# A change to a kernel

A Trainium2 kernel in raw Bass. Each change is traced through the code before it is run; then its result is given, and at the end why.

## The inputs

From the reference program:

~~~python
D_MODEL = 1024
BATCH = 1
SEQ = 512
DEPTH = 1
DEC_BATCH = 8
DEC_SEQ = 16
PAST_LEN = 256
CHUNK = 64
D_A = 512
A_GROUPS = 4
A_GROUP_DIM = D_A // A_GROUPS
GMLP_CHUNK = 128
D_B = 512
B_HEADS = 8
B_HEAD_DIM = D_B // B_HEADS
CONV_WIDTH = 4
LRU_C = 8.0
D_IN = 2 * D_A + 2 * D_B
D_MIX = D_A + D_B
PEER_HEADS = 8
N_KEYS = 128
N_EXPERTS = N_KEYS * N_KEYS
D_KEY = 256
D_HALF = D_KEY // 2
PEER_TOPK = 16
PEER_BLOCK = 128
EPS = 1e-6
kernel_name = "hybrid_gmlp_rglru_peer_stream_step"
_drawn_inputs = setup_inputs
def setup_inputs(seed: int = 0) -> dict:
    key = jax.random.key(seed)
    ks = jax.random.split(key, 32)
    f32 = jnp.float32
    nrm = lambda k, shape, s: jax.random.normal(k, shape, f32) * s
    gain = lambda k, shape: 1.0 + 0.01 * jax.random.normal(k, shape, f32)
    a0 = jax.random.uniform(ks[13], (DEPTH, D_B), f32, 0.9, 0.999) ** (1.0 / LRU_C)
    lam = jnp.log(a0) - jnp.log1p(-a0)
    return {
        "x_prompt": jax.random.normal(ks[0], (BATCH, SEQ, D_MODEL), f32),
        "x_sample": jax.random.normal(ks[1], (DEC_BATCH, DEC_SEQ, D_MODEL), f32),
        "state_conv": jax.random.normal(ks[2], (DEPTH, DEC_BATCH, CONV_WIDTH - 1, D_B), f32),
        "state_lru": 0.5 * jax.random.normal(ks[3], (DEPTH, DEC_BATCH, D_B), f32),
        "g_mix": gain(ks[4], (DEPTH, D_MODEL)),
        "w_in": nrm(ks[5], (DEPTH, D_MODEL, D_IN), D_MODEL ** -0.5),
        "g_v": gain(ks[6], (DEPTH, D_A)),
        "w_s": nrm(ks[7], (DEPTH, A_GROUPS, GMLP_CHUNK, GMLP_CHUNK), GMLP_CHUNK ** -0.5),
        "b_s": 1.0 + 0.1 * jax.random.normal(ks[8], (DEPTH, A_GROUPS, GMLP_CHUNK), f32),
        "conv_w": nrm(ks[9], (DEPTH, CONV_WIDTH, D_B), CONV_WIDTH ** -0.5),
        "conv_b": nrm(ks[10], (DEPTH, D_B), 0.02),
        "w_a": nrm(ks[11], (DEPTH, B_HEADS, B_HEAD_DIM, B_HEAD_DIM), B_HEAD_DIM ** -0.5),
        "b_a": nrm(ks[12], (DEPTH, D_B), 0.02),
        "w_i": nrm(ks[14], (DEPTH, B_HEADS, B_HEAD_DIM, B_HEAD_DIM), B_HEAD_DIM ** -0.5),
        "b_i": nrm(ks[15], (DEPTH, D_B), 0.02),
        "lam": lam,
        "g_out_a": gain(ks[16], (DEPTH, D_A)),
        "g_out_b": gain(ks[17], (DEPTH, D_B)),
        "w_out": nrm(ks[18], (DEPTH, D_MIX, D_MODEL), D_MIX ** -0.5),
        "g_ffn": gain(ks[19], (DEPTH, D_MODEL)),
        "w_q": nrm(ks[20], (DEPTH, D_MODEL, PEER_HEADS * D_KEY), D_MODEL ** -0.5),
        "k_sub1": nrm(ks[21], (DEPTH, N_KEYS, D_HALF), D_HALF ** -0.5),
        "k_sub2": nrm(ks[22], (DEPTH, N_KEYS, D_HALF), D_HALF ** -0.5),
        "u_tab": nrm(ks[23], (DEPTH, N_EXPERTS, D_MODEL), D_MODEL ** -0.5),
        "v_tab": nrm(ks[24], (DEPTH, N_EXPERTS, D_MODEL), PEER_HEADS ** -0.5),
        "g_final": gain(ks[25], (D_MODEL,)),
    }
def setup_inputs(seed=0):
    import zlib
    import numpy as np
    out = dict(_drawn_inputs(seed))
    spreads = {}
    factors = {'g_mix': 10.779,
     'g_v': 30.24,
     'b_a': 7.835,
     'b_i': 6.561,
     'g_out_a': 30.649,
     'g_out_b': 31.888,
     'g_ffn': 25.224,
     'g_final': 174.883,
     'conv_b': 3.157}
    for name, (base, spread) in spreads.items():
        noise = np.random.default_rng([zlib.crc32(name.encode()), seed]).standard_normal(out[name].shape)
        drawn = base * np.exp(spread * noise) if base else spread * noise
        out[name] = __import__('jax').numpy.asarray(drawn.astype(out[name].dtype))
    for name, factor in factors.items():
        out[name] = (out[name] * factor).astype(out[name].dtype)
    return out
~~~

## The kernel

This version passes the check below. Parts that the changes do not touch are left out, as marked.

~~~python
from contextlib import ExitStack
import concourse.bass as bass
from concourse import mybir
F32 = mybir.dt.float32
I32 = mybir.dt.int32
U32 = mybir.dt.uint32
ALU = mybir.AluOpType
ACT = mybir.ActivationFunctionType
AX_X = mybir.AxisListType.X
P = 128
D = 1024
DC = D // P
DH = 512
HC = DH // P
GROUPS = 4
TILES = 5
NB, NT = 8, 16
TAPS = 4
HIST = TAPS - 1
SEGS = NT + HIST
HEADS = 8
TOPK = 16
SLOTS = HEADS * TOPK
RING = 8
PAIRS = SLOTS // 2
CHOOSE_AT = [41 + 5 * (h // 2) + 2 * (h % 2) for h in range(HEADS - 1)] + [PAIRS - 1]
DIAGS = 4
PW = 256
PIECES = 12
NORMS = 9
EPS = 1e-6
LOWEST = -3.0e38
LRU_C = 8.0
COLS = {}
_at = 0
for _name, _n in (("g_mix", DC), ("g_a", HC), ("g_b", HC), ("conv_w", HC * TAPS), ("conv_b", HC), ("b_a", HC),
                  ("b_i", HC), ("lam", HC), ("bs_prompt", GROUPS), ("bs_sample", GROUPS)):
    COLS[_name] = (_at, _at + _n)
    _at += _n
NCOLS = _at
class When:
    def __init__(self, offset, reg=None):
        self.offset, self.reg = offset, reg
    def __call__(self, per, k):
        fixed = self.offset * per + k
        return fixed if self.reg is None else self.reg * per + fixed
class Steps:
    def __init__(self, eng, own, held):
        self.eng, self.own, self.held = eng, own, held
        self.per, self.count, self.last = 0, 0, None
    def after(self):
        if self.last is not None:
            self.eng.wait_ge(*self.last)
    def after_held(self):
        self.after()
        self.eng.sem_inc(self.held, 1)
    def step(self, ins, n):
        self.count += 1
        ins.then_inc(self.own, 1)
        self.last = (self.own, n(self.per, self.count))
    def gives(self, ins, sem, value):
        ins.then_inc(sem, 1)
        self.last = (sem, value)
def hybrid_layer(nc, x_all, cols, conv_state, lru_state, w_in, w_out, w_q, ws_t, w_a, w_i, keys_t, rows, experts,
                 y_all, v_rows, state_sample, state_prompt):
    with ExitStack() as ctx:
        def sb(name, shape, dt=F32):
            return ctx.enter_context(nc.sbuf_tensor(name, [P] + shape, dt))
        def sem(name):
            return ctx.enter_context(nc.semaphore(name))
# ... lines 71 to 74 left out
        h2n = sb("h2n", [D])
        x1 = sb("x1", [D])
        h2 = sb("h2", [D])
# ... lines 78 to 83 left out
        xbuf = sb("xbuf", [HC, NB * SEGS])
        xc = sb("xc", [HC, P])
        hl = ug[:].rearrange("p (m t) -> p m t", m=HC)
        g_ffn = sb("g_ffn", [D])
        g_fin = sb("g_fin", [D])
        g_v = sb("g_v", [DH])
# ... lines 90 to 92 left out
        keys = sb("keys", [2, P])
        ident = sb("ident", [P])
        ones = sb("ones", [2])
        iota_i = sb("iota_i", [TOPK], I32)
        iota = sb("iota", [TOPK])
# ... lines 98 to 101 left out
        carry = sb("carry", [HC, NB])
        cin = sb("cin", [HC, NB])
        last = sb("last", [HC, NB * (HIST + 1)])
# ... lines 105 to 131 left out
        ws_s = ring[:, 0, 0:GROUPS * P].rearrange("p (g n) -> p g n", g=GROUPS)
        accY = ctx.enter_context(nc.psum_tensor("accY", [P, 2, 512], F32))
        ps = [ctx.enter_context(nc.psum_tensor(f"psF{i}", [P, 512], F32)) for i in range(4)]
        pt = ctx.enter_context(nc.psum_tensor("psT", [P, 2, 512], F32))
        par_in = sem("par_in")
        rows_in = sem("rows_in")
        wq_in = sem("wq_in")
        ws_in = sem("ws_in")
        wsp_in = sem("wsp_in")
        wab_in = sem("wab_in")
        st_in = sem("st_in")
# ... lines 143 to 145 left out
        pool_set = sem("pool_set")
        dve_set = sem("dve_set")
        act_set = sem("act_set")
        dve_step = sem("dve_step")
# ... lines 150 to 170 left out
        yb_done = sem("yb_done")
        ybsq_done = sem("ybsq_done")
        ybT_done = sem("ybT_done")
        ssqb_done = sem("ssqb_done")
        x1_done = sem("x1_done")
        h2_done = sem("h2_done")
        q_done = sem("q_done")
        qT_done = sem("qT_done")
        sc_done = sem("sc_done")
        best_done = sem("best_done")
        soft_done = sem("soft_done")
        idx_ready = sem("idx_ready")
        xn_free = sem("xn_free")
        gat = [sem(f"gathered{r}") for r in range(RING)]
        dots = sem("dots")
        egelu = sem("egelu")
        diags = sem("diags")
        vdone = sem("vdone")
        y_taken = sem("y_taken")
        y_sq = sem("y_sq")
        y_ready = sem("y_ready")
        y_out = sem("y_out")
        v_out = sem("v_out")
        st_ready = sem("st_ready")
        st_out = sem("st_out")
        block = ctx.enter_context(nc.Block())
        def col(name, j=0, n=1):
            a = COLS[name][0] + j
            return par[:, a:a + n]
        def many(name, width):
            a, b = COLS[name]
            return par[:, a:b].unsqueeze(2).to_broadcast([P, b - a, width])
        uses = [len(range(r, SLOTS, RING)) for r in range(RING)]
        w_in_v = w_in.rearrange("(c p) n -> p c n", p=P)
# ... lines 205 to 209 left out
        def _(sp):
            def load_front(n):
                if n.offset or n.reg is not None:
                    sp.wait_ge(xn_free, n(1, 0))
                sp.dma_start(xn[:], x_all[bass.ds(n(P, 0), P), :]).then_inc(x_in, 16)
            def load_piece(n, k):
                if k >= 2 or n.offset or n.reg is not None:
                    sp.wait_ge(piece_done, n(PIECES, k - 1))
                sp.dma_start(wbuf[:, k % 2], pieces[k]).then_inc(w_in_s[k % 2], 16)
            def store_y(m):
                sp.wait_ge(y_ready, m(1, 1))
                sp.dma_start(y_all[bass.ds(m(P, 0), P), :], x1[:]).then_inc(y_out, 16)
            first = When(0)
            load_front(first)
            sp.dma_start(par[:], cols).then_inc(par_in, 16)
            load_piece(first, 0)
            load_piece(first, 1)
            for k in range(2, 8):
                load_piece(first, k)
            sp.wait_ge(v_done, 1)
            sp.dma_start(v_rows, vg[:]).then_inc(v_out, 16)
            for k in range(8, PIECES):
                load_piece(first, k)
            sp.dma_start(wq[:], w_q.rearrange("(c p) n -> p c n", p=P)).then_inc(wq_in, 16)
            sp.wait_ge(st_ready, 1)
            sp.dma_start(state_sample, last[:].rearrange("p m s -> p (m s)")).then_inc(st_out, 16)
            with sp.Fori(0, TILES - 1) as i:
                n, m = When(1, i), When(0, i)
                load_front(n)
                for k in range(PIECES):
                    load_piece(n, k)
                store_y(m)
            sp.wait_ge(st_ready, TILES)
            sp.dma_start(state_prompt, last[:].rearrange("p m s -> p (m s)")).then_inc(st_out, 16)
            store_y(When(TILES - 1))
            sp.wait_ge(v_out, 16)
            sp.wait_ge(st_out, 32)
            sp.wait_ge(y_out, 16 * TILES)
        @block.gpsimd
        def _(pool):
            nc.gpsimd.memset(eps[:], EPS).then_inc(eps_set, 1)
            nc.gpsimd.memset(ws_s, 0.0).then_inc(pool_set, 1)
            nc.gpsimd.memset(wab[:], 0.0).then_inc(pool_set, 1)
            nc.gpsimd.memset(wib[:], 0.0).then_inc(pool_set, 1)
            pool.wait_ge(pool_set, 3)
            for b in range(NB):
                pool.dma_start(ws_s[b * NT:(b + 1) * NT, :, b * NT:(b + 1) * NT],
                               ws_t[0:NT, :, 0:NT]).then_inc(ws_in, 16)
            for w, sbw in ((w_a, wab), (w_i, wib)):
                for e in range(2):
                    pool.dma_start(sbw[64 * e:64 * e + 64, :, 64 * e:64 * e + 64],
                                   w.rearrange("(m e) i j -> e i m j", e=2)[e]).then_inc(wab_in, 16)
            pool.dma_start(g_v[:], rows[0:1, 2 * D:2 * D + DH].to_broadcast([P, DH])).then_inc(rows_in, 16)
            pool.dma_start(ws[:], ws_t).then_inc(wsp_in, 16)
            pool.dma_start(xbuf[:].rearrange("p m (b s) -> p m b s", b=NB)[:, :, :, 0:HIST],
                           conv_state).then_inc(st_in, 16)
            pool.dma_start(carry[:], lru_state).then_inc(st_in, 16)
            pool.dma_start(g_ffn[:], rows[0:1, 0:D].to_broadcast([P, D])).then_inc(rows_in, 16)
            pool.dma_start(g_fin[:], rows[0:1, D:2 * D].to_broadcast([P, D])).then_inc(rows_in, 16)
            pool.dma_start(keys[:], keys_t).then_inc(rows_in, 16)
            nc.gpsimd.memset(ones[:], 1.0).then_inc(pool_set, 1)
            nc.gpsimd.iota(iota_i[:], [[1, TOPK]], 0, 0).then_inc(pool_set, 1)
            nc.gpsimd.memset(ident[:], 0.0).then_inc(pool_set, 1)
            pool.wait_ge(pool_set, 6)
            nc.gpsimd.affine_select(out=ident[:], in_=ident[:], compare_op=ALU.not_equal, fill=1.0, base=0,
                                    pattern=[[-1, P]], channel_multiplier=1).then_inc(pool_set, 1)
            pool.wait_ge(ws_in, 16 * NB)
            nc.gpsimd.affine_select(out=ws_s, in_=ws_s, compare_op=ALU.is_ge, fill=0.0, base=0,
                                    pattern=[[0, GROUPS], [1, P]], channel_multiplier=-1).then_inc(pool_set, 1)
            pool.wait_ge(wsp_in, 16)
            nc.gpsimd.affine_select(out=ws[:], in_=ws[:], compare_op=ALU.is_ge, fill=0.0, base=0,
                                    pattern=[[0, GROUPS], [1, P]], channel_multiplier=-1).then_inc(pool_set, 1)
            def gather_tile(m):
                for s in range(SLOTS):
                    if s % TOPK == 0:
                        pool.wait_ge(idx_ready, m(HEADS, s // TOPK + 1))
                        pool.sem_inc(pool_held, 1)
                    before = s - RING if s >= RING else s + (SLOTS - 1 - s) // RING * RING - SLOTS
                    pool.wait_ge(vdone, m(SLOTS, SLOTS + before + 1))
                    pool.sem_inc(pool_held, 1)
                    nc.gpsimd.indirect_dma_start(ring[:, s % RING], None, experts,
                                                 bass.IndirectOffsetOnAxis(ap=idc[:, s:s + 1], axis=0)
                                                 ).then_inc(gat[s % RING], 16)
            with pool.Fori(0, TILES) as i:
                gather_tile(When(0, i))
        @block.vector
        def _(v):
            st = Steps(v, dve_step, dve_held)
            V = nc.vector
# ... lines 299 to 317 left out
                v.wait_ge(dve_set, done)
                V.scalar_tensor_tensor(out=lt[:, 4], in0=lt[:, 4], scalar=1.0 / k, in1=lt[:, 3], op0=ALU.add,
                                       op1=ALU.mult).then_inc(dve_set, 1)
                done += 1
            v.wait_ge(dve_set, done)
            V.scalar_tensor_tensor(out=lt[:, 4], in0=lt[:, 4], scalar=1.0, in1=lt[:, 5], op0=ALU.add,
                                   op1=ALU.mult).then_inc(dve_set, 1)
            V.tensor_scalar(lt[:, 0], col("lam", 0, HC), 0.0, LRU_C, ALU.min, ALU.mult).then_inc(dve_set, 1)
            done += 2
            v.wait_ge(dve_set, done)
            V.scalar_tensor_tensor(out=lamc[:], in0=lt[:, 4], scalar=-2.0 * LRU_C, in1=lt[:, 0], op0=ALU.mult,
                                   op1=ALU.add).then_inc(dve_set, 1)
            v.wait_ge(pool_set, 7)
            V.tensor_copy(iota[:], iota_i[:]).then_inc(dve_set, 1)
            v.wait_ge(dve_set, done + 2)
            def rstd(n, j):
                st.step(V.reciprocal(rs[:, j:j + 1], rms[:, j:j + 1]), n)
            def front(p, n, sample):
                xs = xbuf[:].rearrange("p m (b s) -> p m b s", b=NB)
                def tap(m, k):
                    return xs[:, m, :, k:k + NT] if sample else xbuf[:, m, k:k + P]
                def seg(t):
                    return t.rearrange("p m (b s) -> p m b s", b=NB if sample else 1)
                if p == 1:
                    v.wait_ge(squares, n(NORMS, 2))
                    rstd(n, 0)
                    st.after()
                    st.gives(V.tensor_scalar(tmpA[:], xn[:], rs[:, 0:1], None, ALU.mult), h_done, n(1, 1))
                if p in (3, 35):
                    second = p == 35
                    v.wait_ge(turned, n(3, 3 if second else 1))
                    for b in range(2):
                        out = hT[:, 4 * b:4 * b + 4, :]
                        src = pt[:, b].rearrange("p (c t) -> p c t", c=4)
                        if second:
                            ins = V.tensor_copy(out, src)
                        else:
                            g = par[:, 4 * b:4 * b + 4].unsqueeze(2).to_broadcast([P, 4, P])
                            ins = V.tensor_tensor(out, src, g, ALU.mult)
                        if b == 0:
                            st.step(ins, n)
                        else:
                            st.gives(ins, hT_done, n(2, 2 if second else 1))
                if p == 7:
                    v.wait_ge(squares, n(NORMS, 4))
                    rstd(n, 1)
                    if sample:
                        v.wait_ge(rows_in, 64)
                    st.after()
                    st.gives(V.scalar_tensor_tensor(out=vg[:], in0=vg[:], scalar=rs[:, 1:2], in1=g_v[:], op0=ALU.mult,
# ... lines 368 to 387 left out
                if p == 13:
                    v.wait_ge(piece_done, n(PIECES, 6))
                    if sample:
                        v.wait_ge(st_in, 32)
                    for m in range(HC):
                        src = ps[2][:, m * P:(m + 1) * P]
# ... lines 394 to 518 left out
            def choose(h, n):
# ... lines 520 to 535 left out
                st.after()
                st.gives(V.tensor_scalar(nmax[:, h % 2:h % 2 + 1], top[:, 0:1], -1.0, None, ALU.mult), best_done,
                         n(HEADS, h + 1))
                st.step(V.tensor_scalar(selu[:, 0], sel[:], 4, None, ALU.logical_shift_right), n)
                st.step(V.tensor_scalar(selu[:, 1], sel[:], TOPK - 1, None, ALU.bitwise_and), n)
                st.after()
                st.step(V.tensor_copy(selfl[:], selu[:]), n)
                for half in range(2):
                    st.after()
                    st.step(V.tensor_tensor(eqm, selfl[:, half].unsqueeze(2).to_broadcast([P, TOPK, TOPK]),
                                            iota[:].unsqueeze(1).to_broadcast([P, TOPK, TOPK]), ALU.is_equal), n)
                    st.after()
                    st.step(V.tensor_tensor(eqm, eqm, idxf[:, half].unsqueeze(1).to_broadcast([P, TOPK, TOPK]),
                                            ALU.mult), n)
                    st.after()
                    st.step(V.tensor_reduce(e12[:, half], eqm, AX_X, ALU.add), n)
                st.after()
                st.gives(V.scalar_tensor_tensor(out=idc[:, h * TOPK:(h + 1) * TOPK], in0=e12[:, 0], scalar=float(P),
                                                in1=e12[:, 1], op0=ALU.mult, op1=ALU.add), idx_ready, n(HEADS, h + 1))
            def weights(h, n):
                v.wait_ge(soft_done, n(HEADS, h + 1))
                if n.offset or n.reg is not None:
                    v.wait_ge(diags, n(SLOTS, (h + 1) * TOPK))
                st.step(V.reciprocal(gsum[:, 2 + h % 2:3 + h % 2], gsum[:, h % 2:h % 2 + 1]), n)
                st.after()
                st.step(V.tensor_scalar(gc[:, h * TOPK:(h + 1) * TOPK], gexp[:, h % 2],
                                        gsum[:, 2 + h % 2:3 + h % 2], None, ALU.mult), n)
            def dot_pair(g, m):
                for s in (2 * g, 2 * g + 1):
                    v.wait_ge(gat[s % RING], m(16 * uses[s % RING], 16 * (s // RING + 1)))
                    if s % 2 == 0:
                        v.wait_ge(egelu, m(PAIRS, PAIRS + g - 3))
                    V.tensor_tensor_reduce(out=ring[:, s % RING, 0:D], in0=ring[:, s % RING, 0:D], in1=h2[:],
                                           scale=1.0, scalar=0.0, op0=ALU.mult, op1=ALU.add,
                                           accum_out=zt[:, s % 8:s % 8 + 1]).then_inc(dots, 1)
            def diag_pair(g, m):
                v.wait_ge(egelu, m(PAIRS, PAIRS + g + 1))
                for s in (2 * g, 2 * g + 1):
                    v.wait_ge(vdone, m(SLOTS, SLOTS + s - DIAGS + 1))
                    V.tensor_scalar(diag[:, s % DIAGS], ident[:], ge[:, s % 8:s % 8 + 1], gc[:, s:s + 1], ALU.mult,
                                    ALU.mult).then_inc(diags, 1)
            def adopt_h2(m):
                st.after()
                st.step(V.tensor_copy(h2[:], h2n[:]), m)
            def adopt_x(m):
                st.after()
                st.gives(V.tensor_copy(x1[:], xn[:]), xn_free, m(1, 1))
            def finish(m):
                v.wait_ge(vdone, m(SLOTS, 2 * SLOTS))
                V.tensor_tensor(x1[:], x1[:], accY[:].rearrange("p a b -> p (a b)"), ALU.add).then_inc(y_taken, 1)
                v.wait_ge(y_sq, m(2, 2))
                V.reciprocal(yrms[:, 2:3], yrms[:, 1:2]).then_inc(y_taken, 1)
                v.wait_ge(y_taken, m(2, 4))
                V.scalar_tensor_tensor(out=x1[:], in0=x1[:], scalar=yrms[:, 2:3], in1=g_fin[:], op0=ALU.mult,
                                       op1=ALU.mult).then_inc(y_ready, 1)
            first = When(0)
            for p in range(PAIRS):
                front(p, first, True)
            st.per = st.count + 0
            adopt_h2(first)
            weights(HEADS - 1, first)
            adopt_x(first)
            per = st.count
            st.per = per
            with v.Fori(0, TILES - 1) as i:
                n, m = When(1, i), When(0, i)
                st.count = 0
                for g in range(PAIRS):
                    dot_pair(g, m)
                    if g == 0:
                        st.last = (xn_free, n(1, 0))
                    diag_pair(g, m)
                    front(g, n, False)
                adopt_h2(n)
                weights(HEADS - 1, n)
                finish(m)
                v.wait_ge(y_out, m(16, 16))
                adopt_x(n)
                assert st.count == per, (st.count, per)
            m = When(TILES - 1)
            for g in range(PAIRS):
                dot_pair(g, m)
                diag_pair(g, m)
            finish(m)
        @block.scalar
        def _(a):
            st = Steps(a, act_step, act_held)
            A = nc.scalar
            a.sem_inc(egelu, PAIRS)
            a.wait_ge(eps_set, 1)
            a.wait_ge(dve_set, 3)
            A.activation(lt[:, 2], lt[:, 1], ACT.Exp).then_inc(act_set, 1)
            def mean_root(n, k, junk, src, j, width):
                A.activation(junk, src, ACT.Square, accum_out=ssq[:, j:j + 1]).then_inc(squares, 1)
                a.wait_ge(squares, n(NORMS, k))
                A.activation(rms[:, j:j + 1], ssq[:, j:j + 1], ACT.Sqrt, bias=eps[:, 0:1],
                             scale=1.0 / width).then_inc(squares, 1)
            def front(p, n):
                if p == 0:
                    a.wait_ge(x_in, n(16, 16))
                    mean_root(n, 1, tmpA[:], xn[:], 0, D)
                if p == 6:
                    a.wait_ge(piece_done, n(PIECES, 2))
                    A.activation(vg[:], ps[0][:], ACT.Gelu_apprx_tanh).then_inc(gelus, 1)
                    a.wait_ge(gelus, n(3, 1))
                    mean_root(n, 3, tmpB[:, 0:DH], vg[:], 1, DH)
                if p == 8:
                    a.wait_ge(piece_done, n(PIECES, 4))
                    A.activation(ug[:], ps[1][:], ACT.Gelu_apprx_tanh).then_inc(gelus, 1)
                if p == 11:
                    a.wait_ge(ya_done, n(1, 1))
                    mean_root(n, 5, tmpB[:, DH:D], ug[:], 2, DH)
                if p == 14:
                    a.wait_ge(piece_done, n(PIECES, 8))
                    A.activation(gg[:].rearrange("p m t -> p (m t)"), ps[3][:], ACT.Gelu_apprx_tanh).then_inc(gelus, 1)
                if p == 16:
                    a.wait_ge(gates_done, n(1, 1))
                    for j in range(2 * HC):
                        ins = A.activation(tmpA[:, j * P:(j + 1) * P], pt[:, j // HC, (j % HC) * P:(j % HC + 1) * P],
                                           ACT.Exp, bias=nbias[:, j:j + 1], scale=-1.0)
                    ins.then_inc(exps_done, 1)
                if p == 18:
                    a.wait_ge(rec_done, n(1, 1))
                    for f, o in ((ACT.Tanh, 0), (ACT.Exp, DH)):
                        for m in range(HC):
                            ins = A.activation(tmpB[:, o + m * P:o + (m + 1) * P], tmpA[:, m * P:(m + 1) * P], f,
                                               scale=lamc[:, m:m + 1])
                    ins.then_inc(decay_done, 1)
                if p == 23:
                    a.wait_ge(yb_done, n(1, 1))
                    A.activation(tmpA[:, 0:DH], hl.rearrange("p m t -> p (m t)"), ACT.Square).then_inc(ybsq_done, 1)
                if p == 20:
                    a.wait_ge(growth_done, n(1, 1))
                    A.activation(tmpB[:, 0:DH], tmpB[:, 0:DH], ACT.Sqrt, scale=-2.0).then_inc(root_done, 1)
                if p == 24:
                    a.wait_ge(ssqb_done, n(1, 1))
                    A.activation(rms[:, 3:4], pt[:, 1, 0:1], ACT.Sqrt, bias=eps[:, 0:1], scale=1.0 / DH
                                 ).then_inc(squares, 1)
                if p == 32:
                    a.wait_ge(x1_done, n(1, 1))
                    mean_root(n, 8, tmpB[:], xn[:], 4, D)
                for r in range(4):
                    if p == 38 + 5 * r:
                        a.wait_ge(q_done, n(4, r + 1))
                        if r >= 2:
                            a.wait_ge(sc_done, n(4, r - 1))
                        A.activation(qT[:, r % 2].rearrange("p q t -> p (q t)"), pt[:, r % 2], ACT.Copy
                                     ).then_inc(qT_done, 1)
                for h in range(HEADS):
                    if p == CHOOSE_AT[h]:
                        o = slice(h % 2, h % 2 + 1)
                        a.wait_ge(best_done, n(HEADS, h + 1))
                        A.activation(gexp[:, h % 2], best[:, h % 2], ACT.Exp, bias=nmax[:, o], accum_out=gsum[:, o]
                                     ).then_inc(soft_done, 1)
            def gelu_pair(g, m):
                a.wait_ge(dots, m(SLOTS, 2 * g + 2))
                o = 2 * g % 8
                a.wait_ge(diags, m(SLOTS, SLOTS + 2 * g - 6))
                A.activation(ge[:, o:o + 2], zt[:, o:o + 2], ACT.Gelu_apprx_tanh).then_inc(egelu, 1)
            def square_y(m):
                a.wait_ge(y_taken, m(2, 3))
                A.activation(tmpB[:], x1[:], ACT.Square, accum_out=yrms[:, 0:1]).then_inc(y_sq, 1)
                a.wait_ge(y_sq, m(2, 1))
                A.activation(yrms[:, 1:2], yrms[:, 0:1], ACT.Sqrt, bias=eps[:, 0:1], scale=1.0 / D
                             ).then_inc(y_sq, 1)
            for p in range(PAIRS):
                front(p, When(0))
            with a.Fori(0, TILES - 1) as i:
                n, m = When(1, i), When(0, i)
                for g in range(PAIRS):
                    gelu_pair(g, m)
                    front(g, n)
                square_y(m)
            m = When(TILES - 1)
            for g in range(PAIRS):
                gelu_pair(g, m)
            square_y(m)
        @block.tensor
        def _(t):
            T = nc.tensor
            def piece(n, k):
                if k == 0:
                    t.wait_ge(hT_done, n(2, 1))
                if k == 8:
                    t.wait_ge(squares, n(NORMS, 7))
                    t.wait_ge(yaT_done, n(1, 1))
                t.wait_ge(w_in_s[k % 2], n(PIECES // 2 * 16, 16 * (k // 2 + 1)))
                w = wbuf[:, k % 2]
                half = slice((k % 2) * PW, (k % 2 + 1) * PW)
                if k < 4:
                    for c in range(DC):
                        ins = T.matmul(ps[k // 2][:, half], hT[:, c], w[:, c], start=c == 0, stop=c == DC - 1)
                elif k < 8:
                    for m in range(PW // P):
                        o = (k % 2) * PW + m * P
                        for c in range(DC):
                            ins = T.matmul(ps[k // 2][:, o:o + P], w[:, c, m * P:(m + 1) * P], hT[:, c],
                                           start=c == 0, stop=c == DC - 1)
                else:
                    j = (k - 8) // 2
                    for c in range(HC):
                        T.matmul(ps[2 * j][:, half], vg[:, c * P:(c + 1) * P], w[:, c], start=c == 0,
                                 stop=c == HC - 1)
                    for c in range(HC):
                        ins = T.matmul(ps[2 * j + 1][:, half], xc[:, c], w[:, HC + c], start=c == 0,
                                       stop=c == HC - 1)
                ins.then_inc(piece_done, 1)
            def front(p, n, sample):
                if p in (2, 34):
                    src = tmpA if p == 2 else h2n
                    if p == 2:
                        t.wait_ge(h_done, n(1, 1))
                    else:
                        t.wait_ge(h2_done, n(1, 1))
                    if p == 2 and sample:
                        t.wait_ge(pool_set, 7)
                    for c in range(DC):
                        ins = T.transpose(pt[:, c // 4, (c % 4) * P:(c % 4 + 1) * P], src[:, c * P:(c + 1) * P],
                                          ident[:])
                    ins.then_inc(turned, 1)
                for pos, k in ((4, 0), (5, 1), (6, 2), (7, 3), (10, 4), (11, 5), (12, 6), (13, 7), (26, 8), (27, 9),
                               (29, 10), (30, 11)):
                    if p == pos:
                        piece(n, k)
                if p == 9:
                    t.wait_ge(v_done, n(1, 1))
                    if sample:
                        t.wait_ge(pool_set, 9)
                    for g in range(GROUPS):
                        ins = T.matmul(ps[0][:, g * P:(g + 1) * P], (ws_s if sample else ws)[:, g],
                                       vg[:, g * P:(g + 1) * P], start=True, stop=True)
                    ins.then_inc(spat_done, 1)
                if p == 11:
                    t.wait_ge(ya_done, n(1, 1))
                    for c in range(HC):
                        ins = T.transpose(pt[:, 0, c * P:(c + 1) * P], ug[:, c * P:(c + 1) * P], ident[:])
                    ins.then_inc(turned, 1)
                if p == 15:
                    t.wait_ge(xc_done, n(1, 1))
                    if sample:
                        t.wait_ge(wab_in, 64)
                    for j, w in enumerate((wab, wib)):
                        for m in range(HC):
                            ins = T.matmul(pt[:, j, m * P:(m + 1) * P], w[:, m], xc[:, m], start=True, stop=True)
                    ins.then_inc(gates_done, 1)
                if p == 24:
                    t.wait_ge(ybsq_done, n(1, 1))
                    for c in range(HC):
                        ins = T.matmul(pt[:, 1, 0:1], tmpA[:, c * P:(c + 1) * P], ones[:, 0:1], start=c == 0,
                                       stop=c == HC - 1)
                    ins.then_inc(ssqb_done, 1)
                    t.wait_ge(ybT_done, n(1, 1))
                for r in range(4):
                    if p in (36 + 5 * r, 37 + 5 * r):
                        first = p == 36 + 5 * r
                        if r == 0 and first:
                            t.wait_ge(hT_done, n(2, 2))
                            if sample:
                                t.wait_ge(wq_in, 16)
                        if r >= 2 and first:
                            t.wait_ge(qT_done, n(4, r - 1))
                        for q in (0, 1) if first else (2, 3):
                            for c in range(DC):
                                ins = T.matmul(pt[:, r % 2, q * P:(q + 1) * P],
                                               wq[:, c, (4 * r + q) * P:(4 * r + q + 1) * P], hT[:, c],
                                               start=c == 0, stop=c == DC - 1)
                        if not first:
                            ins.then_inc(q_done, 1)
                    if p == 39 + 5 * r:
                        t.wait_ge(qT_done, n(4, r + 1))
                        if sample and r == 0:
                            t.wait_ge(rows_in, 64)
                        for q in range(4):
                            ins = T.matmul(ps[r][:, q * P:(q + 1) * P], qT[:, r % 2, q], keys[:, q % 2], start=True,
                                           stop=True)
                        ins.then_inc(sc_done, 1)
            def weigh_pair(g, m):
                if g == 0:
                    t.wait_ge(y_taken, m(2, 1))
                for s in (2 * g, 2 * g + 1):
                    t.wait_ge(diags, m(SLOTS, SLOTS + s + 1))
                    for j in range(2):
                        ins = T.matmul(accY[:, j], diag[:, s % DIAGS], ring[:, s % RING, D + j * 512:D + (j + 1) * 512],
                                       start=s == 0, stop=s == SLOTS - 1)
                    ins.then_inc(vdone, 1)
            t.sem_inc(vdone, SLOTS)
            for p in range(PAIRS):
                front(p, When(0), True)
            with t.Fori(0, TILES - 1) as i:
                n, m = When(1, i), When(0, i)
                for g in range(PAIRS):
                    weigh_pair(g, m)
                    front(g, n, False)
            m = When(TILES - 1)
            for g in range(PAIRS):
                weigh_pair(g, m)
def kernel(**inputs):
    import numpy as np
    import concourse.bacc as bacc
    from concourse.bass_utils import run_bass_kernel_spmd
    a = {k: np.asarray(x) for k, x in inputs.items()}
    def by_channel(x):
        x = x.reshape(x.shape[:-1] + (x.shape[-1] // P, P))
        return np.moveaxis(x, (-1, -2), (0, 1)).reshape(P, -1)
    bs = a["b_s"][0].T
    cols = np.concatenate([
        by_channel(a["g_mix"][0]), by_channel(a["g_out_a"][0]), by_channel(a["g_out_b"][0]),
        by_channel(a["conv_w"][0]), by_channel(a["conv_b"][0]), by_channel(a["b_a"][0]), by_channel(a["b_i"][0]),
        by_channel(a["lam"][0]), bs, np.concatenate([bs[0:NT]] * NB, axis=0)], axis=1)
    feed = {
        "x_all": np.concatenate([a["x_sample"].reshape(NB * NT, D), a["x_prompt"].reshape(-1, D)], axis=0),
        "cols": cols,
        "conv_state": by_channel(a["state_conv"][0]).reshape(P, HC, NB, HIST),
        "lru_state": by_channel(a["state_lru"][0]).reshape(P, HC, NB),
        "w_in": a["w_in"][0], "w_out": a["w_out"][0], "w_q": a["w_q"][0],
        "ws_t": np.transpose(a["w_s"][0], (2, 0, 1)),
        "w_a": a["w_a"][0], "w_i": a["w_i"][0],
        "keys_t": np.stack([a["k_sub1"][0].T, a["k_sub2"][0].T], axis=1),
        "rows": np.concatenate([a["g_ffn"][0], a["g_final"], a["g_v"][0]])[None, :],
        "experts": np.concatenate([a["u_tab"][0], a["v_tab"][0]], axis=1),
    }
    feed = {k: np.ascontiguousarray(x) for k, x in feed.items()}
    nc = bacc.Bacc("TRN2", target_bir_lowering=False, num_devices=1)
    args = [nc.dram_tensor(k, x.shape, mybir.dt.from_np(x.dtype), kind="ExternalInput").ap() for k, x in feed.items()]
    outs = {"y_all": (TILES * P, D), "v_rows": (P, DH), "state_sample": (P, HC * NB * (HIST + 1)),
            "state_prompt": (P, HC * NB * (HIST + 1))}
    args += [nc.dram_tensor(k, s, F32, kind="ExternalOutput").ap() for k, s in outs.items()]
    hybrid_layer(nc, *args)
    got = run_bass_kernel_spmd(nc, [feed], core_ids=[0]).results[0]
    y = got["y_all"]
    ss = got["state_sample"].reshape(P, HC, NB * (HIST + 1))
    sp = got["state_prompt"].reshape(P, HC, NB * (HIST + 1))
    def channels(x):
        x = np.moveaxis(x, (1, 0), (-2, -1))
        return np.ascontiguousarray(x.reshape(x.shape[:-2] + (DH,)))
    conv_s = channels(ss[:, :, 0:NB * HIST].reshape(P, HC, NB, HIST))[None]
    lru_s = channels(ss[:, :, NB * HIST:])[None]
    conv_p = channels(sp[:, :, 0:HIST])[None, None]
    lru_p = channels(sp[:, :, HIST])[None, None]
    return (y[P:].reshape(1, -1, D), y[0:P].reshape(NB, NT, D), conv_p, lru_p, conv_s, lru_s,
            got["v_rows"].reshape(1, NB, NT, DH))
~~~

## The check

Each version is built for the chip and then run in the instruction-level simulator with its race detector on. The run must end, and the outputs must be finite and agree with the reference within bounds. A version can fail by a data race, a semaphore race, a deadlock, NaN or inf, wrong values, a read of memory that it has not written, or a refusal by the build. The simulator fills memory that was never written with NaN and refuses most reads of bytes that still belong to an earlier tile.

## Change 1, to the kernel above

~~~diff
--- before.py
+++ after.py
@@ -23,7 +23,10 @@
 SLOTS = HEADS * TOPK
 RING = 8
 PAIRS = SLOTS // 2
-CHOOSE_AT = [41 + 5 * (h // 2) + 2 * (h % 2) for h in range(HEADS - 1)] + [PAIRS - 1]
+LEAD = 4
+STEPS = PAIRS - LEAD
+EARLY = {45: 0, 47: 1, 49: 2, 51: 3}
+CHOOSE_AT = [41 + 5 * (h // 2) + 2 * (h % 2) for h in range(HEADS - 1)] + [PAIRS - LEAD - 1]
 DIAGS = 4
 PW = 256
 PIECES = 12
@@ -180,6 +183,7 @@
         best_done = sem("best_done")
         soft_done = sem("soft_done")
         idx_ready = sem("idx_ready")
+        h2_ready = sem("h2_ready")
         xn_free = sem("xn_free")
         gat = [sem(f"gathered{r}") for r in range(RING)]
         dots = sem("dots")
@@ -248,34 +252,34 @@
         @block.gpsimd
         def _(pool):
             nc.gpsimd.memset(eps[:], EPS).then_inc(eps_set, 1)
+            nc.gpsimd.memset(ident[:], 0.0).then_inc(pool_set, 1)
+            pool.wait_ge(pool_set, 1)
+            nc.gpsimd.affine_select(out=ident[:], in_=ident[:], compare_op=ALU.not_equal, fill=1.0, base=0,
+                                    pattern=[[-1, P]], channel_multiplier=1).then_inc(pool_set, 1)
+            nc.gpsimd.iota(iota_i[:], [[1, TOPK]], 0, 0).then_inc(pool_set, 1)
+            nc.gpsimd.memset(ones[:], 1.0).then_inc(pool_set, 1)
             nc.gpsimd.memset(ws_s, 0.0).then_inc(pool_set, 1)
             nc.gpsimd.memset(wab[:], 0.0).then_inc(pool_set, 1)
             nc.gpsimd.memset(wib[:], 0.0).then_inc(pool_set, 1)
-            pool.wait_ge(pool_set, 3)
+            pool.dma_start(g_v[:], rows[0:1, 2 * D:2 * D + DH].to_broadcast([P, DH])).then_inc(rows_in, 16)
+            pool.wait_ge(pool_set, 7)
             for b in range(NB):
                 pool.dma_start(ws_s[b * NT:(b + 1) * NT, :, b * NT:(b + 1) * NT],
                                ws_t[0:NT, :, 0:NT]).then_inc(ws_in, 16)
+            pool.wait_ge(ws_in, 16 * NB)
+            nc.gpsimd.affine_select(out=ws_s, in_=ws_s, compare_op=ALU.is_ge, fill=0.0, base=0,
+                                    pattern=[[0, GROUPS], [1, P]], channel_multiplier=-1).then_inc(pool_set, 1)
+            pool.dma_start(xbuf[:].rearrange("p m (b s) -> p m b s", b=NB)[:, :, :, 0:HIST],
+                           conv_state).then_inc(st_in, 16)
+            pool.dma_start(carry[:], lru_state).then_inc(st_in, 16)
             for w, sbw in ((w_a, wab), (w_i, wib)):
                 for e in range(2):
                     pool.dma_start(sbw[64 * e:64 * e + 64, :, 64 * e:64 * e + 64],
                                    w.rearrange("(m e) i j -> e i m j", e=2)[e]).then_inc(wab_in, 16)
-            pool.dma_start(g_v[:], rows[0:1, 2 * D:2 * D + DH].to_broadcast([P, DH])).then_inc(rows_in, 16)
+            pool.dma_start(g_ffn[:], rows[0:1, 0:D].to_broadcast([P, D])).then_inc(rows_in, 16)
+            pool.dma_start(keys[:], keys_t).then_inc(rows_in, 16)
+            pool.dma_start(g_fin[:], rows[0:1, D:2 * D].to_broadcast([P, D])).then_inc(rows_in, 16)
             pool.dma_start(ws[:], ws_t).then_inc(wsp_in, 16)
-            pool.dma_start(xbuf[:].rearrange("p m (b s) -> p m b s", b=NB)[:, :, :, 0:HIST],
-                           conv_state).then_inc(st_in, 16)
-            pool.dma_start(carry[:], lru_state).then_inc(st_in, 16)
-            pool.dma_start(g_ffn[:], rows[0:1, 0:D].to_broadcast([P, D])).then_inc(rows_in, 16)
-            pool.dma_start(g_fin[:], rows[0:1, D:2 * D].to_broadcast([P, D])).then_inc(rows_in, 16)
-            pool.dma_start(keys[:], keys_t).then_inc(rows_in, 16)
-            nc.gpsimd.memset(ones[:], 1.0).then_inc(pool_set, 1)
-            nc.gpsimd.iota(iota_i[:], [[1, TOPK]], 0, 0).then_inc(pool_set, 1)
-            nc.gpsimd.memset(ident[:], 0.0).then_inc(pool_set, 1)
-            pool.wait_ge(pool_set, 6)
-            nc.gpsimd.affine_select(out=ident[:], in_=ident[:], compare_op=ALU.not_equal, fill=1.0, base=0,
-                                    pattern=[[-1, P]], channel_multiplier=1).then_inc(pool_set, 1)
-            pool.wait_ge(ws_in, 16 * NB)
-            nc.gpsimd.affine_select(out=ws_s, in_=ws_s, compare_op=ALU.is_ge, fill=0.0, base=0,
-                                    pattern=[[0, GROUPS], [1, P]], channel_multiplier=-1).then_inc(pool_set, 1)
             pool.wait_ge(wsp_in, 16)
             nc.gpsimd.affine_select(out=ws[:], in_=ws[:], compare_op=ALU.is_ge, fill=0.0, base=0,
                                     pattern=[[0, GROUPS], [1, P]], channel_multiplier=-1).then_inc(pool_set, 1)
@@ -327,7 +331,7 @@
             v.wait_ge(dve_set, done)
             V.scalar_tensor_tensor(out=lamc[:], in0=lt[:, 4], scalar=-2.0 * LRU_C, in1=lt[:, 0], op0=ALU.mult,
                                    op1=ALU.add).then_inc(dve_set, 1)
-            v.wait_ge(pool_set, 7)
+            v.wait_ge(pool_set, 3)
             V.tensor_copy(iota[:], iota_i[:]).then_inc(dve_set, 1)
             v.wait_ge(dve_set, done + 2)
             def rstd(n, j):
@@ -561,6 +565,8 @@
                 st.step(V.tensor_scalar(gc[:, h * TOPK:(h + 1) * TOPK], gexp[:, h % 2],
                                         gsum[:, 2 + h % 2:3 + h % 2], None, ALU.mult), n)
             def dot_pair(g, m):
+                if g == 0:
+                    v.wait_ge(h2_ready, m(1, 1))
                 for s in (2 * g, 2 * g + 1):
                     v.wait_ge(gat[s % RING], m(16 * uses[s % RING], 16 * (s // RING + 1)))
                     if s % 2 == 0:
@@ -576,47 +582,56 @@
                                     ALU.mult).then_inc(diags, 1)
             def adopt_h2(m):
                 st.after()
-                st.step(V.tensor_copy(h2[:], h2n[:]), m)
+                st.gives(V.tensor_copy(h2[:], h2n[:]), h2_ready, m(1, 1))
             def adopt_x(m):
                 st.after()
                 st.gives(V.tensor_copy(x1[:], xn[:]), xn_free, m(1, 1))
-            def finish(m):
+            def take_y(m):
                 v.wait_ge(vdone, m(SLOTS, 2 * SLOTS))
                 V.tensor_tensor(x1[:], x1[:], accY[:].rearrange("p a b -> p (a b)"), ALU.add).then_inc(y_taken, 1)
+            def norm_y(m):
                 v.wait_ge(y_sq, m(2, 2))
                 V.reciprocal(yrms[:, 2:3], yrms[:, 1:2]).then_inc(y_taken, 1)
                 v.wait_ge(y_taken, m(2, 4))
                 V.scalar_tensor_tensor(out=x1[:], in0=x1[:], scalar=yrms[:, 2:3], in1=g_fin[:], op0=ALU.mult,
                                        op1=ALU.mult).then_inc(y_ready, 1)
             first = When(0)
-            for p in range(PAIRS):
+            for p in range(STEPS):
+                if p in EARLY:
+                    dot_pair(EARLY[p], first)
+                    diag_pair(EARLY[p], first)
                 front(p, first, True)
-            st.per = st.count + 0
-            adopt_h2(first)
+                if p == 34:
+                    adopt_h2(first)
             weights(HEADS - 1, first)
             adopt_x(first)
             per = st.count
             st.per = per
             with v.Fori(0, TILES - 1) as i:
                 n, m = When(1, i), When(0, i)
-                st.count = 0
-                for g in range(PAIRS):
+                st.count, st.last = 0, (xn_free, n(1, 0))
+                for g in range(LEAD, PAIRS):
                     dot_pair(g, m)
+                    diag_pair(g, m)
+                    front(g - LEAD, n, False)
+                adopt_h2(n)
+                for g in range(LEAD):
+                    dot_pair(g, n)
                     if g == 0:
-                        st.last = (xn_free, n(1, 0))
-                    diag_pair(g, m)
-                    front(g, n, False)
-                adopt_h2(n)
-                weights(HEADS - 1, n)
-                finish(m)
+                        weights(HEADS - 1, n)
+                        take_y(m)
+                    if g == 2:
+                        norm_y(m)
+                    diag_pair(g, n)
                 v.wait_ge(y_out, m(16, 16))
                 adopt_x(n)
                 assert st.count == per, (st.count, per)
             m = When(TILES - 1)
-            for g in range(PAIRS):
+            for g in range(LEAD, PAIRS):
                 dot_pair(g, m)
                 diag_pair(g, m)
-            finish(m)
+            take_y(m)
+            norm_y(m)
         @block.scalar
         def _(a):
             st = Steps(a, act_step, act_held)
@@ -698,16 +713,22 @@
                 a.wait_ge(y_sq, m(2, 1))
                 A.activation(yrms[:, 1:2], yrms[:, 0:1], ACT.Sqrt, bias=eps[:, 0:1], scale=1.0 / D
                              ).then_inc(y_sq, 1)
-            for p in range(PAIRS):
-                front(p, When(0))
+            first = When(0)
+            for p in range(STEPS):
+                if p in EARLY:
+                    gelu_pair(EARLY[p], first)
+                front(p, first)
             with a.Fori(0, TILES - 1) as i:
                 n, m = When(1, i), When(0, i)
-                for g in range(PAIRS):
+                for g in range(LEAD, PAIRS):
                     gelu_pair(g, m)
-                    front(g, n)
-                square_y(m)
+                    front(g - LEAD, n)
+                for g in range(LEAD):
+                    gelu_pair(g, n)
+                    if g == 0:
+                        square_y(m)
             m = When(TILES - 1)
-            for g in range(PAIRS):
+            for g in range(LEAD, PAIRS):
                 gelu_pair(g, m)
             square_y(m)
         @block.tensor
@@ -748,7 +769,7 @@
                     else:
                         t.wait_ge(h2_done, n(1, 1))
                     if p == 2 and sample:
-                        t.wait_ge(pool_set, 7)
+                        t.wait_ge(pool_set, 2)
                     for c in range(DC):
                         ins = T.transpose(pt[:, c // 4, (c % 4) * P:(c % 4 + 1) * P], src[:, c * P:(c + 1) * P],
                                           ident[:])
@@ -759,8 +780,7 @@
                         piece(n, k)
                 if p == 9:
                     t.wait_ge(v_done, n(1, 1))
-                    if sample:
-                        t.wait_ge(pool_set, 9)
+                    t.wait_ge(pool_set, 8 if sample else 9)
                     for g in range(GROUPS):
                         ins = T.matmul(ps[0][:, g * P:(g + 1) * P], (ws_s if sample else ws)[:, g],
                                        vg[:, g * P:(g + 1) * P], start=True, stop=True)
@@ -819,15 +839,20 @@
                                        start=s == 0, stop=s == SLOTS - 1)
                     ins.then_inc(vdone, 1)
             t.sem_inc(vdone, SLOTS)
-            for p in range(PAIRS):
-                front(p, When(0), True)
+            first = When(0)
+            for p in range(STEPS):
+                if p in EARLY:
+                    weigh_pair(EARLY[p], first)
+                front(p, first, True)
             with t.Fori(0, TILES - 1) as i:
                 n, m = When(1, i), When(0, i)
-                for g in range(PAIRS):
+                for g in range(LEAD, PAIRS):
                     weigh_pair(g, m)
-                    front(g, n, False)
+                    front(g - LEAD, n, False)
+                for g in range(LEAD):
+                    weigh_pair(g, n)
             m = When(TILES - 1)
-            for g in range(PAIRS):
+            for g in range(LEAD, PAIRS):
                 weigh_pair(g, m)
 def kernel(**inputs):
     import numpy as np
~~~

### Trace

1. The diff, in order.
- Constants: LEAD=4, STEPS=60, EARLY={45:0, 47:1, 49:2, 51:3}; CHOOSE_AT[7] moves from 63 to 59.
- New semaphore h2_ready.
- Pool setup is reordered: pool_set, ws_in, rows_in, wsp_in, st_in, wab_in; buffers ident, iota_i, ones, ws_s, wab, wib, g_v, ws, xbuf, carry, g_ffn, g_fin, keys.
- The Vector wait before reading iota_i goes from pool_set 7 to 3.
- dot_pair(0) waits on h2_ready. adopt_h2 gives h2_ready instead of dve_step. finish splits into take_y and norm_y.
- Vector, Scalar and Tensor loops: pairs 0-3 of tile n move into the end of the preceding iteration, or into the first front. front(p) runs beside pair p+4.
- Tensor waits on pool_set: 2 at p=2; 8 (sample) or 9 (otherwise) at p=9.

2. pool_set counts. Increments: ident memset 1, ident select 2, iota 3, ones 4, ws_s 5, wab 6, wib 7, ws_s select 8, ws select 9. `pool.wait_ge(pool_set, 1)` precedes the ident select and `pool.wait_ge(pool_set, 7)` precedes DMAs into ws_s and wab/wib. The ws_s select waits for ws_in 128, the ws select for wsp_in 16. Vector at 3 has iota_i and also ident, which diag_pair reads. Tensor at 2 has ident, and at 8 has ws_s and ones (used at p=24). In the loop, 9 covers ws.

3. Could value 2 or 3 be met by a later Pool instruction? The Trainium skill's GPSIMD page says an instruction completes when all eight cores are done, and the Tensor page says each Q7 is strict FIFO. So iota cannot complete on all cores before the select in front of it has, and the counts come in order. The cross-core stale-read warning concerns a dependent Pool read; each of the three selects has a wait on its producer.

4. DMA totals. rows_in still receives four transfers, and its users wait for 64, the full sum, so order among g_v, g_ffn, keys and g_fin is immaterial. st_in is waited at 32 and wab_in at 64, also full sums. None of Pool's setup waits needs another engine.

5. Initial credits. egelu gets 64 and vdone 128 in printed lines. Credits on diags and y_taken are not printed; the unchanged waits imply 128 on diags (gelu_pair(0, tile 0) needs 122, weigh needs 128+s+1) and 2 on y_taken (square_y of tile 0 needs 3 after one take). These are taken as given by the constants of the passing code.

6. Does Tensor overwrite accY before it is taken? weigh_pair(0,n) waits y_taken n(2,1)=2i+3. With credit 2, take_y of tile i brings 2+2i+1=2i+3. For i=0 that is 3, for i=3 it is 9. The start=True matmul therefore follows the read. For the first tile the wait is 1, met by the credit.

7. Loop end as a cycle check, i=0, n=1. Vector: adopt_h2 gives h2_ready 2; dot_pair(0,n) waits h2_ready 2, gat[0] and gat[1], egelu 64+61=125. egelu after tile 0 is 128, so it is met. Gather slot 0 of tile 1 waits vdone 128+128-8+1=249, slot 120 of tile 0; Tensor reaches it at pair 60 without any new Vector step. weights(7,n) waits diags 256, which is credit 128 plus tile 0's 128. take_y waits vdone 256; Tensor does weigh_pair(63), then front(59), which has no Tensor work, so the wait is met. Scalar does gelu_pair(0,n), whose dots come before take_y, then square_y. diag_pair(0,n) waits egelu 129, from that gelu. norm_y at g=2 waits y_sq 2, from square_y, which Scalar issues before gelu_pair(1,n). SP's store_y has only y_ready to wait for, and adopt_x then waits y_out 16. No cycle appears; middle iterations add the same amounts.

8. Early pairs in the first tile. At p=45 Vector, Scalar and Tensor insert pair 0. dot needs h2_ready 1 (adopt_h2 after front(34)), egelu 61, gat after idx_ready 1 (choose(0), p=41). Gathers 0-7 need vdone 121..128, covered by the credit. Scalar reaches gelu_pair(0) after its p=43 work, which needs q_done 2 from Tensor p=42 and best_done 2 from choose(1). Tensor at 45 has already done scores r=1 at 44. Pairs 1-3 at 47, 49 and 51 likewise depend only on lower positions; scores r=2 at 49 precede choose(4) at 51.

9. Is gc[:,0:8] written before diag_pair at p=45? weights(0) is called in left-out lines of front; its call position is not visible. choose(1) is at 43 and reuses the two-deep gexp scheme, leaving room for weights(0) there. No printed line contradicts it, nor proves it.

10. ws_s shares ring slot 0. Its read is Tensor p=9 of tile 0; the gather needs idx_ready 1 from p=41, downstream of that matmul through scores. The early pairs do not advance the gather, whose wait is unchanged.

11. h2 hazards. adopt_h2(n) overwrites h2 after diag_pair(63,m), which waited for egelu of pair 63, hence for both dots that read h2. The new h2 is read only after h2_ready i+2. h2n in tile 0 is copied at 34 following st.after on the last front step. Lines producing h2n are left out, but h2_done must be reached by p=34, since Tensor waits for it there.

12. gc and idc reuse. weights(h,n) waits diags for 16(h+1) slots of m, and front now sits four pairs behind, so it is met earlier. choose(7,n) at front 59 comes after dot_pair(63,m), so all gathers have landed when idc[:,112:128] changes. choose(6) at 56 sits beside pair 60, past pair 55. Any further guard at the top of choose is left out.

13. Position range. Latest work: queries 51 and 52, qT 53, scores 54, choose 56 and 59; all are below STEPS=60. CHOOSE_AT[6]=56 stays below 59.

14. x1, tmpB and yrms. take_y writes x1 before y_taken; square_y reads after 2i+3; norm_y writes after y_sq 2i+2; adopt_x waits y_out. tmpB is overwritten by square_y after choose(7,n) finished, since Vector issues take_y later and choose waits out its eqm reads. eqm's home is left out.

15. st counters. adopt_h2 no longer counts in either path, so first-tile and loop totals still match, as the assert demands. st.last begins the loop as (xn_free, i+1), given by the previous adopt_x. weights' last step is waited by adopt_x, so gc[112:128] is settled long before pair 56.

16. Weighing. Counts, credits and cycles close. The riskiest new accesses are weigh_pair(0,n) into accY, closed by `t.wait_ge(y_taken, m(2, 1))`, and the early diag_pair's read of gc, resting on an unseen call. Forecast: it should pass.

Verdict before the run: it passes the check (chance of passing: 86 in 100).

### Result

The version passed the check.

## Why change 1 passed

A near version failed with a data race:

~~~text
RaceCondition: Single-core race (core 0)
READ(h2) without proper synchronization with prior op WRITE(h2) which is DVE instruction #1006, but this READ is only synchronized with DVE instructions through #1005.
Prior Instruction I-4172 : DVE TensorCopy wait:S[idx_ready]>=R[DVE_tmp_4169] out=[dt.float32@h2_set:[[1024, 128], [1, 1024]]] in=[dt.float32@h2n_set:[[1024, 128], [1, 1024]]]  update:S[dve_step]++1
[cut]
~~~

From that version to this one:

~~~diff
--- before.py
+++ after.py
@@ -184,4 +184,5 @@
         soft_done = sem("soft_done")
         idx_ready = sem("idx_ready")
+        h2_ready = sem("h2_ready")
         xn_free = sem("xn_free")
         gat = [sem(f"gathered{r}") for r in range(RING)]
@@ -565,4 +566,6 @@
                                         gsum[:, 2 + h % 2:3 + h % 2], None, ALU.mult), n)
             def dot_pair(g, m):
+                if g == 0:
+                    v.wait_ge(h2_ready, m(1, 1))
                 for s in (2 * g, 2 * g + 1):
                     v.wait_ge(gat[s % RING], m(16 * uses[s % RING], 16 * (s // RING + 1)))
@@ -580,5 +583,5 @@
             def adopt_h2(m):
                 st.after()
-                st.step(V.tensor_copy(h2[:], h2n[:]), m)
+                st.gives(V.tensor_copy(h2[:], h2n[:]), h2_ready, m(1, 1))
             def adopt_x(m):
                 st.after()
~~~

The easiest place to break was `h2` at the end of the loop. There `adopt_h2(n)` is followed at once by `dot_pair(0, n)`, whose `in1=h2[:]` reads the bytes just copied.

The other waits in `dot_pair` are on `gat` and `egelu`, and neither covers the copy. In this version `st.gives(V.tensor_copy(h2[:], h2n[:]), h2_ready, m(1, 1))` and `v.wait_ge(h2_ready, m(1, 1))` pair exactly: value 1 for the first tile, i+2 in loop trip i.

The near version counted the copy on `dve_step` and nothing waited for it before `dot_pair(0, n)` read `h2`. Its message names `I-4172`, a copy into `h2` that waited for `idx_ready` at a register value. That fits the loop copy, whose `st.after()` waits for the last choose. The reader was synchronized only through #1005, one short of #1006; it is likely the first dot of `dot_pair(0, n)`.

The old kernel had `weights(HEADS - 1, n)` after the copy. Its `st.after()` waited for a later `dve_step` value than the copy's, before any dot.

The deciding rule, that program order on Vector does not order a write before a read, comes from the message. The Trainium skill's VectorE page agrees: the DRAIN does not make a same-engine read-after-write safe. The near version on a chip: not run.

The trace in hindsight. The forecast was right. Step 11 decided it, with "The new h2 is read only after h2_ready i+2"; step 7 recounts the value 2 for trip 0. Neither says that `gat` and `egelu` leave the copy uncovered, and step 16 ranks `accY` and `gc` as riskier.

Step 5 rested on credits for `diags` and `y_taken` that are not printed, and step 9 on an unseen `weights(0)` call. Steps 11, 12 and 14 leaned in part on left-out lines for `h2n`, `choose` and `eqm`. The pass settles these doubts for the simulator only.

To carry over. When a read is moved up directly behind a copy on the same Vector queue, check that a wait covers that copy's own increment, because the wait that used to cover it may sit in the calls now placed after the read.
